# A change to a kernel

A Trainium2 kernel in raw Bass. Each change is traced through the code before it is run; then its result is given, and at the end why.

## The inputs

From the reference program:

~~~python
D_MODEL = 1024
BATCH = 1
SEQ = 2048
DEPTH = 1
CHUNK = 64
RMS_EPS = 1e-6
GDN_HEADS = 8
GDN_DK = 128
GDN_DV = 128
GDN_CONV = 4
SWA_HEADS = 16
SWA_KV_HEADS = 2
SWA_HEAD_DIM = 64
SWA_WINDOW = 128
SWA_BAND_CHUNKS = SWA_WINDOW // CHUNK
REL_BUCKETS = 32
REL_MAX_DIST = 128
GDN_QK_W = GDN_HEADS * GDN_DK
GDN_V_W = GDN_HEADS * GDN_DV
GDN_CONV_CH = 2 * GDN_QK_W + GDN_V_W
SWA_Q_W = SWA_HEADS * SWA_HEAD_DIM
SWA_KV_W = SWA_KV_HEADS * SWA_HEAD_DIM
IN_SPLITS = (GDN_QK_W, GDN_QK_W, GDN_V_W, GDN_HEADS, GDN_HEADS, GDN_V_W,
             SWA_Q_W, SWA_KV_W, SWA_KV_W, SWA_Q_W, D_MODEL, D_MODEL)
D_IN = sum(IN_SPLITS)
SPLIT_POINTS = tuple(int(v) for v in np.cumsum(IN_SPLITS)[:-1])
kernel_name = "hybrid_gdn_swa_sink_gated_merge"
_drawn_inputs = setup_inputs
def setup_inputs(seed: int = 0) -> dict:
    key = jax.random.key(seed)
    ks = jax.random.split(key, 14)
    f32 = jnp.float32
    nrm = jax.random.normal
    x = nrm(ks[0], (BATCH, SEQ, D_MODEL), f32)
    norm_w = 1.0 + 0.02 * nrm(ks[1], (DEPTH, D_MODEL), f32)
    w_in = nrm(ks[2], (DEPTH, D_MODEL, D_IN), f32) * D_MODEL ** -0.5
    conv_w = nrm(ks[3], (DEPTH, GDN_CONV, GDN_CONV_CH), f32) * GDN_CONV ** -0.5
    a_log = jnp.log(jax.random.uniform(ks[4], (DEPTH, GDN_HEADS), f32, minval=1.0, maxval=16.0))
    dt = jnp.exp(jax.random.uniform(ks[5], (DEPTH, GDN_HEADS), f32,
                                    minval=math.log(1e-3), maxval=math.log(1e-1)))
    dt_bias = dt + jnp.log(-jnp.expm1(-dt))
    gdn_norm_w = 1.0 + 0.02 * nrm(ks[6], (DEPTH, GDN_DV), f32)
    attn_sinks = nrm(ks[7], (DEPTH, SWA_HEADS), f32)
    w_o_a = nrm(ks[8], (DEPTH, GDN_V_W, D_MODEL), f32) * GDN_V_W ** -0.5
    w_o_b = nrm(ks[9], (DEPTH, SWA_Q_W, D_MODEL), f32) * SWA_Q_W ** -0.5
    w_out = nrm(ks[10], (DEPTH, D_MODEL, D_MODEL), f32) * D_MODEL ** -0.5
    rel_bias = 0.5 * nrm(ks[11], (REL_BUCKETS, SWA_HEADS), f32)
    final_norm_w = 1.0 + 0.02 * nrm(ks[12], (D_MODEL,), f32)
    return {"x": x, "norm_w": norm_w, "w_in": w_in, "conv_w": conv_w, "a_log": a_log,
            "dt_bias": dt_bias, "gdn_norm_w": gdn_norm_w, "attn_sinks": attn_sinks,
            "w_o_a": w_o_a, "w_o_b": w_o_b, "w_out": w_out, "rel_bias": rel_bias,
            "final_norm_w": final_norm_w}
def setup_inputs(seed=0):
    import zlib
    import numpy as np
    out = dict(_drawn_inputs(seed))
    spreads = {}
    factors = {'norm_w': 4.999, 'gdn_norm_w': 8.0, 'attn_sinks': 8.0, 'final_norm_w': 2.887}
    for name, (base, spread) in spreads.items():
        noise = np.random.default_rng([zlib.crc32(name.encode()), seed]).standard_normal(out[name].shape)
        drawn = base * np.exp(spread * noise) if base else spread * noise
        out[name] = __import__('jax').numpy.asarray(drawn.astype(out[name].dtype))
    for name, factor in factors.items():
        out[name] = (out[name] * factor).astype(out[name].dtype)
    return out
~~~

## The kernel

This version passes the check below. Parts that the changes do not touch are left out, as marked.

~~~python
from contextlib import ExitStack
import numpy as np
import concourse.bass as bass
from concourse import mybir
P = 128
D = 1024
KT = D // P
SEQ = 2048
TB = 512
NB = SEQ // TB
NT = TB // P
H = 8
CH = 64
NC = TB // CH
DH = 64
CONV = 4
TILE = KT * P
EPS = 1e-6
# ... lines 19 to 25 left out
SLOTS = 3
# ... lines 27 to 31 left out
IDENT, UPTO, AFTER, NEGSTRICT, ONES = range(5)
# ... lines 33 to 44 left out
USES = tile_uses()
USE = {use: n for n, use in enumerate(USES)}
WEIGHTS = list(dict.fromkeys((kind, i) for kind, _, i in USES))
WEIGHT = [WEIGHTS.index((kind, i)) for kind, _, i in USES]
# ... lines 49 to 61 left out
        self.eng, self.sem, self.base, self.k = eng, sem, base, 0
# ... lines 63 to 70 left out
def build_program(nc, x, w_tiles, norm_w, gdn_norm_w, decay_bias, step_const, bias, final_w, masks, saved, out):
    with ExitStack() as ctx:
        def sb(name, shape, dt=F32):
            return ctx.enter_context(nc.sbuf_tensor(name, shape, dt))
        def sem(name, n=None):
            if n is None:
                return ctx.enter_context(nc.semaphore(name))
            return [ctx.enter_context(nc.semaphore(f"{name}{i}")) for i in range(n)]
        hT_hi = sb("hT_hi", [P, KT, TB], F32R)
        hT_lo = sb("hT_lo", [P, KT, TB], F32R)
        oa_hi = sb("oa_hi", [P, H, TB], F32R)
        oa_lo = sb("oa_lo", [P, H, TB], F32R)
        ob_hi = sb("ob_hi", [P, H, TB], F32R)
        ob_lo = sb("ob_lo", [P, H, TB], F32R)
        w_raw = sb("w_raw", [P, 2, TILE])
        w_sl = sb("w_sl", [P, SLOTS, 2, TILE], F32R)
        area1 = sb("area1", [P, 7 * TB])
        area2 = sb("area2", [P, 15 * TB])
        kb = sb("kb", [P, CH + TB])
        vb = sb("vb", [P, CH + TB])
        vwin = sb("vwin", [P, NC, P])
        zraw = sb("zraw", [P, 3, CONV - 1 + TB])
        hist = sb("hist", [P, H, 3, CONV - 1])
        za = sb("za", [P, 2, TB])
        zb = sb("zb", [P, 2, TB])
# ... lines 96 to 101 left out
        mk = sb("mk", [P, 5, P])
        after_r = sb("after_r", [P, P], F32R)
# ... lines 104 to 106 left out
        fw = sb("fw", [P, D])
        bias_sb = sb("bias_sb", [P, 2, 2, P])
        stc = sb("stc", [P, 2, 3 * CONV + 1])
        nw = sb("nw", [P, KT])
        gnw = sb("gnw", [P, 1])
        db = sb("db", [P, 2, H])
        nea = sb("nea", [P, H])
        ba = sb("ba", [P, NT, 2 * H])
        pa = sb("pa", [P, 6, NT, H])
        sc_all = sb("sc_all", [P, 5, NT, H])
# ... lines 117 to 123 stand in the diff
        qo = sb("qo", [P, 2, NT])
        rqo = sb("rqo", [P, 2, NT])
        kn = sb("kn", [P, NT])
        rk2 = sb("rk2", [P, NT])
# ... lines 128 to 139 left out
        qkv = area1[:, 0:6 * TB].rearrange("p (r i t) -> p r i t", r=2, i=3)
        def scratch(i, n=1):
            return area2[:, i * TB:(i + n) * TB]
        def chunks(ap):
            return ap.rearrange("p (t c) -> p t c", t=NT)
        g_up = [gu[:, 0, :, :], gu[:, 1, :, :]]
        dec = chunks(scratch(1))
        dec_u = chunks(scratch(2))
        dec_n = chunks(scratch(3))
# ... lines 149 to 151 left out
        p_sb = [blocks(area2[:, 4 * TB:4 * TB + NT * CH]), blocks(area2[:, 4 * TB + NT * CH:5 * TB])]
        z_sb = p_sb[0]
        ptt = chunks(scratch(5))
        od = blocks(area2[:, 6 * TB:6 * TB + NT * CH])
        t11 = blocks(area2[:, 6 * TB + NT * CH:7 * TB])
        tt = chunks(scratch(8))
        junk_q, junk_k = chunks(scratch(4)), chunks(scratch(9))
        attn = dec
        kd = chunks(scratch(11))
        vr = chunks(scratch(12))
        o_sb = chunks(scratch(13))
        ez = [scratch(10), scratch(14)]
        lg = dec_n
        pts = dec_u
# ... lines 166 to 172 stand in the diff
        gate += [area1[:, i * TB:(i + 1) * TB] for i in (3, 4, 5)] + [scratch(i) for i in range(8, 15)]
        bank = [ctx.enter_context(nc.psum_tensor(f"bank{i}", [P, TB], F32)) for i in range(8)]
        def bch(i):
            return bank[i][:, :].rearrange("p (t c) -> p t c", t=NT)
        def pv(b):
            return b[:, 0:NT * CH].rearrange("p (t c) -> p t c", t=NT)
        const_in = sem("const_in")
        zeroed = sem("zeroed")
        const_ready = sem("const_ready")
        raw_in = sem("raw_in", 2)
        hi_ready = sem("hi_ready")
        lo_ready = sem("lo_ready")
        w_saved = sem("w_saved", SLOTS)
# ... lines 186 to 196 stand in the diff
        h_lo = sem("h_lo")
        ba_done = sem("ba_done")
        ba_read = sem("ba_read")
        vwin_t = sem("vwin_t")
# ... lines 201 to 215 left out
        ot_read = sem("ot_read")
# ... lines 217 to 272 left out
        x2_landed = sem("x2_landed")
        res_half = sem("res_half")
        res_ready = sem("res_ready")
        y_ssq = sem("y_ssq")
# ... lines 277 to 282 stand in the diff
        act_pro = sem("act_pro")
        DVE_PRO, DVE_HEAD, DVE_PROJ, ACT_PRO = 12, 20, 10, 3
        def after(eng, s, n):
            if n > 0:
                eng.wait_ge(s, n)
        block = ctx.enter_context(nc.Block())
        @block.sync
        def _(sp):
# ... lines 291 to 296 stand in the diff
                s, f = n % SLOTS, WEIGHT[n]
                if FRESH[n]:
                    sp.wait_ge(lo_ready, f + 1)
                    sp.dma_start(saved[f], w_sl[:, s, :, :].rearrange("p a n -> p (a n)").bitcast(F32)).then_inc(w_saved[s], 16)
                    if f + 2 < TILES:
                        load_raw(f + 2)
                else:
                    if FRESH[n - SLOTS]:
                        sp.wait_ge(w_saved[s], 16 * saves(n - SLOTS))
                    first = WEIGHT.index(f)
                    sp.wait_ge(w_saved[first % SLOTS], 16 * saves(first))
                    sp.wait_ge(tile_done, n - SLOTS + 1)
                    sp.dma_start(w_sl[:, s, :, :].rearrange("p a n -> p (a n)").bitcast(F32), saved[f]).then_inc(w_in[s], 16)
        @block.gpsimd
        def _(pool):
# ... lines 312 to 318 left out
            def low_part(n):
                f, s = WEIGHT[n], n % SLOTS
# ... lines 321 to 323 left out
            fresh = iter([n for n in range(len(USES)) if FRESH[n]])
            def low(count):
                for _ in range(count):
                    for n in [next(fresh, None)]:
                        if n is not None:
                            low_part(n)
            def power(dst, src, n, src_ready, value, ready):
                pool.wait_ge(src_ready, value)
                pool.tensor_tensor(dst, src, half[:, 0:n], ALU.pow).then_inc(ready, 1)
            def decays(h, n1):
                pool.wait_ge(sc_ready, n1)
                pool.wait_ge(g_split, (n1 - 1) // H + 1)
                for up, g in zip(g_up, (g_hi[:, :, :].bitcast(F32), g_lo[:, :, :])):
                    ins = pool.tensor_tensor(up, mk[:, UPTO:UPTO + 1, :].to_broadcast([P, NT, P]),
                                             g[:, :, h, None].to_broadcast([P, NT, P]), ALU.mult)
                ins.then_inc(gup_ready, 1)
            def head(h, n1, last):
                power(rk[:, :], ssk[:, :], NT, ssk_ready, n1, rk_ready)
                pool.wait_ge(dec_ready, n1)
                pool.tensor_tensor(dec_n, dec, mk[:, NEGSTRICT:NEGSTRICT + 1, :].to_broadcast([P, NT, P]),
# ... lines 344 to 346 left out
                    pool.wait_ge(dec_done, n1)
                    decays(h + 1, n1 + 1)
                low(2)
# ... lines 350 to 358 stand in the diff
                decays(0, b * H + 1)
                if b == 0:
                    low(SLOTS)
                for h in range(H):
                    head(h, b * H + h + 1, h == H - 1)
                low(GATE_TILES - FILL_GATES - SLOTS - 1)
                if b + 1 < NB:
# ... lines 366 to 383 stand in the diff
                if n >= SLOTS and FRESH[n - SLOTS]:
                    act.wait_ge(w_saved[s], 16 * saves(n - SLOTS))
                act.activation(w_sl[:, s, 0, :], w_raw[:, f % 2, :], ACT.Copy).then_inc(hi_ready, 1)
            def product(n):
                act.wait_ge(tile_done, n + 1)
            def rounds(n):
                return n + SLOTS < len(USES) and FRESH[n + SLOTS]
# ... lines 391 to 415 stand in the diff
                ch = Chain(act, act_pro, b * ACT_PRO)
                product(n)
                act.activation(ba_t, bank[bank_of(n)][:, :], ACT.Copy).then_inc(z_read[bank_of(n)], 1)
# ... lines 419 to 421 left out
                ch.inc(act.activation(kb[:, 0:CH], kb[:, TB:TB + CH], ACT.Copy))
                ch.link(act.activation(vb[:, 0:CH], vb[:, TB:TB + CH], ACT.Copy))
                product(n + 1)
                act.activation(kb[:, CH:CH + TB], bank[bank_of(n + 1)][:, :], ACT.Copy).then_inc(z_read[bank_of(n + 1)], 1)
                refill(n + 1)
                yield
                act.wait_ge(pre_exp, b1)
# ... lines 429 to 431 left out
                act.activation(vb[:, CH:CH + TB], bank[bank_of(n + 2)][:, :], ACT.Copy).then_inc(z_read[bank_of(n + 2)], 1)
                act.wait_ge(sp_in, b1)
# ... lines 434 to 436 left out
                for v, bk in enumerate((7, 6)):
                    act.wait_ge(vwin_t, b * 2 + v + 1)
                    act.activation(vwin[:, v * NT:(v + 1) * NT, :], bch(bk), ACT.Copy).then_inc(vwin_ready, 1)
                yield
                act.wait_ge(cums, b1)
                act.activation(sc_all[:, EGC:ETAIL + 1, :, :].rearrange("p q t h -> p (q t h)"),
                               bank[7][:, 0:3 * NT * H], ACT.Exp).then_inc(ecums, 1)
                assert ch.k == ACT_PRO
                yield
            def project(b, h):
                par, n1, n = h % 2, b * H + h + 1, USE["head", b, h * HEAD_TILES]
# ... lines 448 to 450 left out
                act.dma_start(bias_sb[:, par, :, :], bias[n1 - 1]).then_inc(step_in, 16)
# ... lines 452 to 454 left out
                def conv_in(i):
                    bk = bank_of(n + i)
                    product(n + i)
                    act.activation(zraw[:, i, CONV - 1:], bank[bk][:, :], ACT.Copy).then_inc(z_read[bk], 1)
# ... lines 459 to 477 left out
                bk = bank_of(n + 3)
# ... lines 479 to 481 left out
                act.activation(qbd[DH:P, :, CH:P], zq[DH:P], ACT.Copy, scale=DH ** -0.5).then_inc(z_read[bk], 1)
# ... lines 483 to 487 left out
                for i in (3, 4):
                    product(n + i + 1)
                    act.wait_ge(silu_ready[i - 2], n1)
                    act.activation(ez[i % 2], bank[bank_of(n + i + 1)][:, :], ACT.Tanh, scale=0.5).then_inc(tanh_z[i], 1)
                    refill(n + i + 1)
                    yield
            def gates(b, js):
                for j in js:
                    n = USE["gate", b, j]
                    product(n)
                    act.activation(gate[j], bank[bank_of(n)][:, :], ACT.Tanh, scale=0.5).then_inc(z_read[bank_of(n)], 1)
# ... lines 499 to 506 left out
            def head(par, n1, fill):
                n4, n6 = ((n1 - 1) * i for i in (NT, LEVELS + 1))
                sc = scs[:, par, :, :]
                def squares(dst, src, ready, i, junk):
                    act.wait_ge(tr_done[i], n1)
                    for t in range(NT):
                        ins = act.activation(junk[:, t, :], src[:, t, :], ACT.Square,
                                             accum_out=dst[:, t:t + 1])
# ... lines 515 to 519 left out
                def p_copy(l):
                    act.wait_ge(p_done, n6 + (l + 1))
                    if l:
                        act.activation(p_sb[l % 2], pv(bank[5]), ACT.Copy).then_inc(p_ready, 1)
                    else:
                        for lo, hi in HALVES:
                            act.activation(p_sb[0][lo:hi], bch(5)[lo:hi, :, lo:hi], ACT.Copy)
                        act.activation(od[CH:P], bch(5)[CH:P, :, 0:CH], ACT.Copy).then_inc(p_ready, 1)
# ... lines 528 to 546 left out
                def softmax_exp(g):
                    act.wait_ge(nmx_ready[g], n1)
                    for t in range(NT):
                        act.activation(lg[:, t, :], lg[:, t, :], ACT.Exp, bias=nmx[:, t:t + 1],
                                       accum_out=psum_row[:, t:t + 1])
                    act.activation(esink[:, :], nmx[:, :], ACT.Exp, bias=sink).then_inc(exp_ready[g], 1)
                def probs_copy(g):
                    act.wait_ge(prt_done[g], n1)
                    act.activation(pts, bch(4), ACT.Copy).then_inc(pts_ready[g], 1)
# ... lines 556 to 562 left out
                act.activation(t11[0:CH], bch(7)[0:CH, :, 0:CH], ACT.Copy).then_inc(t11_ready, 1)
                def state(t):
# ... lines 565 to 568 left out
                    act.activation(y_sb[:, t % 2, :], bank[5][:, 0:P], ACT.Copy).then_inc(y_ready, 1)
# ... lines 570 to 588 left out
            pro = prologue(0)
            next(pro)
            next(pro)
            next(pro)
            first = project(0, 0)
            next(first)
            next(pro)
            next(first)
            next(first)
            next(pro)
            for _ in first:
                pass
            for b in range(NB):
                b1 = b + 1
                for h in range(H):
                    gen = project(b, h + 1) if h + 1 < H else last_fill(b)
                    def fill(n):
                        for _ in range(n):
                            next(gen, None)
                    head(h % 2, b * H + h + 1, fill)
                more = b + 1 < NB
                if more:
                    act.wait_ge(ot_done, b1 * H)
                    load_x(b1)
                for j in range(FILL_GATES, GATE_TILES):
                    for _ in gates(b, (j,)):
# ... lines 615 to 620 stand in the diff
                        h_high(b1, 2 * c + 1)
                    n = USE["ya", b, c]
                    if rounds(n):
                        product(n)
                        refill(n)
                if more:
                    act.wait_ge(xt_done, (b + 2) * KT)
                act.dma_start(y_out, x[b]).then_inc(x2_landed, 16)
                for c in range(KT):
                    n = USE["yb", b, c]
# ... lines 631 to 634 left out
                    act.activation(oa_hi[:, c, :], gate[2 * c], ACT.Copy, scale=0.5).then_inc(m_hi, 1)
                pro = prologue(b1) if more else iter(())
                next(pro, None)
                next(pro, None)
                next(pro, None)
                for i in range(OUT_TILES):
                    n = USE["out", b, i]
                    if rounds(n):
                        product(n)
# ... lines 644 to 661 stand in the diff
            def copy(dst, src):
                return dve.tensor_scalar(dst, src, 1.0, None, ALU.mult)
            def norm_x(j):
# ... lines 665 to 696 stand in the diff
                dve.wait_ge(ba_done, b1)
                dve.tensor_copy(ba[:, :, :], bch(6)[:, :, 0:2 * H]).then_inc(ba_read, 1)
                dve.wait_ge(ba_read, b1)
                y = pa[:, 0, :, :]
                ch.inc(dve.tensor_tensor(y, ba[:, :, H:2 * H], db[:, 1:2, :].to_broadcast([P, NT, H]), ALU.add))
# ... lines 702 to 704 left out
                dve.wait_ge(exps, b1)
                e, w = pa[:, 3, :, :], pa[:, 4, :, :]
                dve.tensor_scalar(w, e, 1.0, None, ALU.add).then_inc(sp_in, 1)
                dve.wait_ge(sp_in, b1)
                ch.link(dve.tensor_scalar(pa[:, 5, :, :], w, -1.0, None, ALU.add))
# ... lines 710 to 713 left out
                ch.link(dve.tensor_tensor(y, y, e, ALU.add))
                ch.link(dve.tensor_scalar(pa[:, 2, :, :], pa[:, 2, :, :], 1.0, None, ALU.add))
                ch.link(dve.reciprocal(sc_all[:, BETA, :, :], pa[:, 2, :, :]))
                dve.wait_ge(lns, b1)
                ch.link(dve.tensor_tensor(y, y, pa[:, 1, :, :], ALU.add))
                dve.tensor_tensor(sc_all[:, G, :, :], y, nea[:, None, :].to_broadcast([P, NT, H]), ALU.mult).then_inc(g_ready, 1)
                dve.wait_ge(g_ready, b1)
# ... lines 721 to 727 left out
            def project(b, h):
                par, n1, hh, n = h % 2, b * H + h + 1, h, USE["head", b, h * HEAD_TILES]
                ch = Chain(dve, dve_proj, (n1 - 1) * DVE_PROJ)
                def silu(i, z, dst, ready):
                    dve.wait_ge(tanh_z[i], n1)
                    dve.scalar_tensor_tensor(dst, ez[i % 2], 1.0, z, ALU.add, ALU.mult).then_inc(ready, 1)
                    yield
                after(dve, head_dve_done, n1 - 2)
                after(dve, ot_done, n1 - 2)
                if h:
                    scalars(b, h)
                ch.inc(copy(zraw[:, :, 0:CONV - 1], hist[:, hh, :, :]))
                dve.wait_ge(step_in, n1 * 32)
                for i in range(3):
                    dve.wait_ge(z_read[bank_of(n + i)], reads_before(n + i) + 1)
                    ch.sync()
                    acc = qkv[:, par, i, :]
                    ch.inc(dve.tensor_scalar(acc, zraw[:, i, 0:TB], stc[:, par, CONV * i:CONV * i + 1], None, ALU.mult))
                    yield
                    for k in range(1, CONV):
                        ch.sync()
                        ins = dve.scalar_tensor_tensor(acc, zraw[:, i, k:k + TB], stc[:, par, CONV * i + k:CONV * i + k + 1],
                                                       acc, ALU.mult, ALU.add)
                        if k < CONV - 1:
                            ch.inc(ins)
                            yield
                        else:
                            ins.then_inc(conv_ready[i], 1)
                    if i == 2:
                        copy(hist[:, hh, :, :], zraw[:, :, TB:TB + CONV - 1]
                             ).then_inc(zraw_free, 1)
                        dve.wait_ge(zraw_free, n1)
                    yield
                    yield from silu(i, acc, acc, silu_ready[i])
                for i, dst in ((3, za), (4, zb)):
                    slot = bank_of(n + i + 1)
                    yield from silu(i, bank[slot][:, :], dst[:, par, :], z_read[slot])
                assert ch.k == DVE_PROJ, ch.k
            def head(b, hh, fill):
# ... lines 767 to 775 left out
                dve.tensor_scalar(ssk[:, :], ssq[:, 1, :], 4 * EPS, None, ALU.add).then_inc(ssk_ready, 1)
# ... lines 777 to 804 left out
                def level(l):
# ... lines 806 to 808 left out
                    if l > 1:
                        dve.wait_ge(tt_ready, n5 + l - 1)
                        dve.tensor_tensor(ptt[:, :, CH:P], bch(6)[:, :, CH:P], ptt[:, :, CH:P], ALU.add).then_inc(tt_ready, 1)
# ... lines 812 to 834 left out
                def quotient(g):
# ... lines 836 to 838 left out
                    dve.tensor_tensor(lg, lg, rden[:, :, None].to_broadcast([P, NT, P]), ALU.mult).then_inc(prob_ready[g], 1)
                def gated(g):
# ... lines 841 to 843 left out
                    dve.tensor_tensor(zb[:, par, part], bank[3][:, 0:NT * CH], zb[:, par, part], ALU.mult).then_inc(pv_read[g], 1)
# ... lines 845 to 863 left out
                for t in range(NT):
# ... lines 865 to 871 left out
                    dve.scalar_tensor_tensor(s_cur[:, (t + 1) % 2, :], s_cur[:, t % 2, :], sc[:, EGL, t:t + 1], bank[6][:, 0:P],
                                             ALU.mult, ALU.add).then_inc(s_ready, 1)
                    dve.wait_ge(ay_done, n4 + (t + 1))
                    dve.wait_ge(o1_ready, n4 + (t + 1))
                    dve.tensor_tensor(o_sb[:, t, :], bank[7][:, 0:P], o1_sb[:, t % 2, :], ALU.add).then_inc(o_ready, 1)
# ... lines 877 to 887 left out
                dve.tensor_scalar(qo[:, 1, :], qo[:, 1, :], 1.0 / (P * P), EPS, ALU.mult, ALU.add).then_inc(qo_ready, 1)
# ... lines 889 to 896 left out
                dve.tensor_tensor(o_sb, o_sb, fo[:, :, None].to_broadcast([P, NT, P]), ALU.mult).then_inc(on_ready, 1)
# ... lines 898 to 901 left out
                dve.scalar_tensor_tensor(zat, bank[4][:, :], gnw[:, 0:1], zat, ALU.mult, ALU.mult).then_inc(ot_read, 1)
                dve.wait_ge(ot_read, n1)
# ... lines 904 to 913 left out
            for b in range(NB):
                b1 = b + 1
                more = b + 1 < NB
                for h in range(H):
                    gen = project(b, h + 1) if h + 1 < H else iter(())
                    def fill(n):
                        for _ in range(n):
                            next(gen, None)
                    head(b, h, fill)
                if more:
                    norm_x(b1)
                for c in range(KT):
                    if more and c < KT // 2:
                        h_scaled(b1, 2 * c)
                        h_scaled(b1, 2 * c + 1)
                    n, g = USE["ya", b, c], USE["gate", b, 2 * c]
                    dve.wait_ge(z_read[bank_of(g)], reads_before(g) + 1)
                    dve.wait_ge(tile_done, n + 1)
                    dve.scalar_tensor_tensor(gate[2 * c], gate[2 * c], 1.0, bank[bank_of(n)][:, :], ALU.add, ALU.mult
                                             ).then_inc(z_read[bank_of(n)], 1)
                    if more and c < KT // 2:
                        h_low(b1, 2 * c)
                        h_low(b1, 2 * c + 1)
# ... lines 937 to 940 left out
                for c in range(KT):
                    n, g = USE["yb", b, c], USE["gate", b, 2 * c + 1]
                    dve.wait_ge(z_read[bank_of(g)], reads_before(g) + 1)
                    dve.wait_ge(tile_done, n + 1)
                    dve.scalar_tensor_tensor(gate[2 * c + 1], gate[2 * c + 1], 1.0, bank[bank_of(n)][:, :], ALU.add, ALU.mult
                                             ).then_inc(z_read[bank_of(n)], 1)
                    dve.wait_ge(z_read[bank_of(n)], reads_before(n) + 1)
                    dve.tensor_tensor(gate[2 * c], gate[2 * c], gate[2 * c + 1], ALU.add).then_inc(merged_ready, 1)
                    dve.wait_ge(merged_ready, b * KT + c + 1)
                    if c:
                        merged_low(c - 1)
                merged_low(KT - 1)
                if more:
# ... lines 954 to 968 stand in the diff
                for t in range(NT):
                    ins = dve.scalar_tensor_tensor(y_out[:, t, :], y_out[:, t, :], sty[:, 4 + t:5 + t], fw[:, :], ALU.mult, ALU.mult)
                ins.then_inc(y_ready2, 1)
                for _ in first:
                    pass
        @block.tensor
        def _(pe):
            def split_mm(dst, a_hi, a_lo, b_hi, b_lo, first, last):
                pe.matmul(dst, a_hi, b_hi, start=first, stop=False)
                pe.matmul(dst, a_hi, b_lo, start=False, stop=False)
                return pe.matmul(dst, a_lo, b_hi, start=False, stop=last)
            def weights(n):
                if FRESH[n]:
# ... lines 982 to 1009 stand in the diff
                pe.wait_ge(z_read[bank_of(USE["pro", b, 2])], reads_before(USE["pro", b, 2]) + 1)
                pe.wait_ge(ba_read, b + 1)
                for g, bk in enumerate((7, 6)):
                    for t in range(NT):
                        c = (g * NT + t) * CH
                        ins = pe.transpose(bank[bk][:, t * P:(t + 1) * P], vb[:, c:c + P], ident)
                    ins.then_inc(vwin_t, 1)
            def beta_decay(b):
                pe.wait_ge(z_read[bank_of(USE["pro", b, 0])], reads_before(USE["pro", b, 0]) + 1)
                pe.wait_ge(h32_ready, (b + 1) * KT)
                for t in range(NT):
                    ins = pe.transpose(bank[6][:, t * P:(t + 1) * P], ba_t[:, t * P:(t + 1) * P], ident)
                ins.then_inc(ba_done, 1)
            def sum_decays(b):
# ... lines 1024 to 1026 left out
                for i, m in enumerate((UPTO, ONES, AFTER)):
                    ins = pe.matmul(bank[7][:, i * NT * H:(i + 1) * NT * H], mk[:, m, :], gs, start=True, stop=True)
                ins.then_inc(cums, 1)
            def project(b, h):
                for k in range(HEAD_TILES):
                    yield from gemm_steps(USE["head", b, h * HEAD_TILES + k], hT_hi, hT_lo)
            def gates(b):
                for j in range(FILL_GATES):
                    yield from gemm_steps(USE["gate", b, j], hT_hi, hT_lo)
            def head(b, par, n1, fill):
# ... lines 1037 to 1044 left out
                pe.matmul(bank[5][:, :], after_r[:, :], g_up[0].rearrange("p t c -> p (t c)"), start=True, stop=False)
                pe.matmul(bank[5][:, :], after_r[:, :], g_up[1].rearrange("p t c -> p (t c)"), start=False, stop=True
# ... lines 1047 to 1142 left out
                for t in range(NT):
                    c = slice(t * P, (t + 1) * P)
                    pe.wait_ge(s_ready if t else s0_ready, n4 + t if t else n1)
                    pe.matmul(bank[5][:, 0:P], k[:, c], s_cur[:, t % 2, :], start=True, stop=True).then_inc(ks_done, 1)
# ... lines 1147 to 1150 left out
                    pe.matmul(bank[2][:, 0:P], q[:, c], s_cur[:, t % 2, :], start=True, stop=True).then_inc(qs_done, 1)
# ... lines 1152 to 1155 left out
                    pe.matmul(bank[5][:, 0:P], tt[:, t, :], r_sb[:, :], start=True, stop=True).then_inc(y_done, 1)
# ... lines 1157 to 1160 left out
                    pe.matmul(bank[6][:, 0:P], kd[:, t, :], y_sb[:, t % 2, :], start=True, stop=True).then_inc(ds_done, 1)
                    if t:
                        pe.wait_ge(o_ready, n4 + t)
                    pe.matmul(bank[7][:, 0:P], attn[:, t, :], y_sb[:, t % 2, :], start=True, stop=True).then_inc(ay_done, 1)
# ... lines 1165 to 1168 left out
                pe.wait_ge(o1_ready, n4 + NT)
                pe.wait_ge(pv_read[1], n1)
                pe.wait_ge(pts_ready[1], n1)
                pe.wait_ge(on_ready, n1)
# ... lines 1173 to 1187 stand in the diff
                if i == KT - 1:
                    values_window(0)
                elif i == 2 * KT - 1:
                    sum_decays(0)
            for b in range(NB):
                more = b + 1 < NB
# ... lines 1194 to 1196 left out
                for h in range(H):
                    gen = project(b, h + 1) if h + 1 < H else gates(b)
                    def fill(n):
                        for _ in range(n):
                            next(gen, None)
                    head(b, h % 2, b * H + h + 1, fill)
# ... lines 1203 to 1215 stand in the diff
                if more:
                    n = USE["pro", b + 1, 0]
                    pe.wait_ge(h_hi, (b + 2) * KT)
                    pe.wait_ge(h_lo, (b + 2) * KT)
                    gemm(n, hT_hi, hT_lo)
                    gemm(n + 1, hT_hi, hT_lo)
                    beta_decay(b + 1)
                    gemm(n + 2, hT_hi, hT_lo)
                for half_n in range(2):
                    for q in range(NT):
                        n = USE["out", b, half_n * NT + q]
                        s = n % SLOTS
                        weights(n)
                        if half_n == 0:
                            pe.wait_ge(m_hi, b * KT + 2 * q + 2)
                            pe.wait_ge(m_lo, b * KT + 2 * q + 2)
                        for t in range(NT):
                            if half_n and q == 0 and t == 0 and more:
                                pe.wait_ge(vwin_ready, (b + 2) * 2)
                                pe.wait_ge(ecums, b + 2)
                            if half_n and q == 0 and t == 2:
                                pe.wait_ge(res_half, b + 1)
                            for kk in range(2):
                                k = 2 * q + kk
                                c = slice(t * P, (t + 1) * P)
# ... lines 1241 to 1246 stand in the diff
                                values_window(b + 1)
                            elif q == 1:
                                sum_decays(b + 1)
                if more:
                    for _ in project(b + 1, 0):
                        pass
OUT_BANKS = ((2, 3, 4, 5), (6, 7, 2, 3))
# ... lines 1254 to 1260 left out
def kernel(x, norm_w, w_in, conv_w, a_log, dt_bias, gdn_norm_w, attn_sinks, w_o_a, w_o_b, w_out, rel_bias, final_norm_w):
# ... lines 1262 to 1268 left out
    at = np.cumsum([0, D, D, D, H, H, D, D, 2 * DH, 2 * DH, D, D, D])
# ... lines 1270 to 1274 left out
    pair = np.arange(D).reshape(2, H, DH).transpose(1, 0, 2).reshape(-1)
    qb, z_b, wob = qb[:, pair], z_b[:, pair], w_o_b[0][pair]
    ba_w = np.concatenate([b_a, a_a, np.zeros((D, P - 2 * H), f32)], axis=1)
# ... lines 1278 to 1284 left out
    for n in range(2):
        for q in range(NT):
            m = w_out[0][2 * q * P:(2 * q + 2) * P, n * TB:(n + 1) * TB]
            tiles.append(m.reshape(2, P, TB).transpose(1, 0, 2).reshape(P, TILE))
# ... lines 1289 to 1294 left out
    bias = np.empty((NB, H, P, 2, P), f32)
# ... lines 1296 to 1298 left out
    bias = bias.reshape(NB * H, P, 2, P)
# ... lines 1300 to 1303 left out
    ins = {
        "x": xb,
        "w_tiles": w_tiles,
        "norm_w": norm_w[0].reshape(KT, P).T,
        "gdn_norm_w": gdn_norm_w[0][:, None],
        "decay_bias": np.broadcast_to(np.stack([a_log[0], dt_bias[0]])[None], (P, 2, H)),
# ... lines 1310 to 1326 left out
~~~

## The check

Each version is built for the chip and then run in the instruction-level simulator with its race detector on. The run must end, and the outputs must be finite and agree with the reference within bounds. A version can fail by a data race, a semaphore race, a deadlock, NaN or inf, wrong values, a read of memory that it has not written, or a refusal by the build. The simulator fills memory that was never written with NaN and refuses most reads of bytes that still belong to an earlier tile.

## Change 1, to the kernel above

~~~diff
--- before.py
+++ after.py
@@ -117,7 +117,7 @@
         scs = sb("scs", [P, 2, 5, NT])
         half = sb("half", [P, 8])
         st4 = sb("st4", [P, 12])
-        sty = sb("sty", [P, 12])
+        sty = sb("sty", [P, 16])
         ssq = sb("ssq", [P, 2, NT])
         ssk = sb("ssk", [P, NT])
         rk = sb("rk", [P, NT])
@@ -166,7 +166,10 @@
         x_sb = area2[:, 0:8 * TB].rearrange("p (t c) -> p t c", t=NT)
         y_out = x_sb
         junk_y = area2[:, 8 * TB:10 * TB]
-        junk_x = zraw[:, :, :].rearrange("p i t -> p (i t)")[:, 0:D]
+        zflat = zraw[:, :, :].rearrange("p i t -> p (i t)")
+        junk_x = zflat[:, 0:D]
+        diag_x = chunks(zflat[:, 0:TB])
+        rstd_x = zflat[:, D:D + TB]
         h32 = [za[:, 1, :], zb[:, 1, :]]
         ba_t = zraw[:, :, :].rearrange("p i t -> p (i t)")[:, 0:TB]
         gate = [area1[:, i * TB:(i + 1) * TB] for i in (0, 1, 2, 6)] + [za[:, 0, :], zb[:, 0, :]]
@@ -186,11 +189,14 @@
         w_in = sem("w_in", SLOTS)
         tile_done = sem("tile_done")
         z_read = sem("z_read", 2)
-        x_landed = sem("x_landed")
+        x_landed = sem("x_landed", NT)
+        fw_in = sem("fw_in")
         x_ssq = sem("x_ssq")
         x_mean = sem("x_mean")
         x_rstd = sem("x_rstd")
-        x_normed = sem("x_normed")
+        x_diag = sem("x_diag")
+        bc_done = sem("bc_done")
+        bc_ready = sem("bc_ready")
         xt_done = sem("xt_done")
         h32_ready = sem("h32_ready")
         h_hi = sem("h_hi")
@@ -277,6 +283,14 @@
         y_mean = sem("y_mean")
         y_rstd = sem("y_rstd")
         y_ready2 = sem("y_final")
+        out_part = sem("out_part")
+        half_added = sem("half_added")
+        row_added = sem("row_added")
+        row_ssq = sem("row_ssq")
+        row_sum = sem("row_sum")
+        row_mean = sem("row_mean")
+        row_rstd = sem("row_rstd")
+        row_final = sem("row_final")
         y_stored = sem("y_stored")
         dve_init, dve_pro, dve_proj, dve_head = sem("dve_init"), sem("dve_pro"), sem("dve_proj"), sem("dve_head")
         dve_out = sem("dve_out")
@@ -291,6 +305,8 @@
             def load_raw(f):
                 after(sp, lo_ready, f - 1)
                 sp.dma_start(w_raw[:, f % 2, :], w_tiles[f]).then_inc(raw_in[f % 2], 16)
+            for t in (2, 3):
+                sp.dma_start(x_sb[:, t, :], x[0][:, t, :]).then_inc(x_landed[t], 16)
             load_raw(0)
             load_raw(1)
             for n in range(len(USES)):
@@ -350,9 +366,9 @@
                 power(rqo[:, :, :].rearrange("p a t -> p (a t)"), qo[:, :, :].rearrange("p a t -> p (a t)"), 2 * NT,
                       qo_ready, n1, rqo_ready)
                 low(2)
+            power(st4[:, 4:8], st4[:, 8:12], NT, x_mean, 1, x_rstd)
             low(SLOTS)
-            power(st4[:, 4:8], st4[:, 8:12], NT, x_mean, 1, x_rstd)
-            pool.wait_ge(const_in, 16 * 6)
+            pool.wait_ge(const_in, 16 * 4)
             low(HEAD_TILES)
             for b in range(NB):
                 after(pool, y_stored, b * 16)
@@ -366,18 +382,21 @@
                     power(st4[:, 4:8], st4[:, 8:12], NT, x_mean, b + 2, x_rstd)
                 if b == 0:
                     low(TILES)
-                power(sty[:, 4:8], sty[:, 8:12], NT, y_mean, b + 1, y_rstd)
+                if b + 1 < NB:
+                    power(sty[:, 4:8], sty[:, 8:12], NT, y_mean, b + 1, y_rstd)
+                else:
+                    for t in range(NT):
+                        power(sty[:, 4 + t:5 + t], sty[:, 8 + t:9 + t], 1, row_mean, t + 1, row_rstd)
         @block.scalar
         def _(act):
-            def load_x(j):
-                act.dma_start(x_sb, x[j]).then_inc(x_landed, 16)
-            load_x(0)
+            def load_x(j, ts=range(NT)):
+                for t in ts:
+                    act.dma_start(x_sb[:, t, :], x[j][:, t, :]).then_inc(x_landed[t], 16)
+            load_x(0, (0, 1))
             act.dma_start(mk[:, :, :], masks).then_inc(const_in, 16)
             act.dma_start(nw[:, :], norm_w).then_inc(const_in, 16)
             act.dma_start(gnw[:, :], gdn_norm_w).then_inc(const_in, 16)
             act.dma_start(db[:, :, :], decay_bias).then_inc(const_in, 16)
-            act.dma_start(bias_sb[:, 0, :, :], bias[0]).then_inc(const_in, 16)
-            act.dma_start(fw[:, :], final_w).then_inc(const_in, 16)
             def high_part(n):
                 f, s = WEIGHT[n], n % SLOTS
                 act.wait_ge(raw_in[f % 2], 16 * (f // 2 + 1))
@@ -391,25 +410,31 @@
             def refill(n):
                 if rounds(n):
                     high_part(n + SLOTS)
-            for n in range(SLOTS):
-                high_part(n)
             def square_x(j):
-                act.wait_ge(x_landed, (j + 1) * 16)
                 after(act, zraw_free, j * H)
                 for t in range(NT):
+                    act.wait_ge(x_landed[t], (j + 1) * 16)
                     act.activation(junk_x, x_sb[:, t, :], ACT.Square, accum_out=st4[:, t:t + 1]).then_inc(x_ssq, 1)
                     act.wait_ge(x_ssq, j * NT + (t + 1))
+            def rstd_rows(j):
+                act.wait_ge(bc_done, j + 1)
+                act.activation(rstd_x, bank[7][:, :], ACT.Copy).then_inc(bc_ready, 1)
             def h_high(j, k):
                 if j:
                     act.wait_ge(tile_done, USE["gate", j - 1, GATE_TILES - 1] + 1)
                 act.wait_ge(h32_ready, j * KT + k + 1)
                 act.activation(hT_hi[:, k, :], h32[k % 2], ACT.Copy).then_inc(h_hi, 1)
             square_x(0)
-            act.wait_ge(const_in, 16 * 6)
+            high_part(0)
+            high_part(1)
+            rstd_rows(0)
+            for k in range(KT):
+                h_high(0, k)
+            high_part(2)
+            act.wait_ge(const_in, 16 * 4)
             act.wait_ge(zeroed, 6)
             act.activation(nea[:, :], db[:, 0, :], ACT.Exp).then_inc(const_ready, 1)
-            for k in range(KT):
-                h_high(0, k)
+            act.dma_start(fw[:, :], final_w).then_inc(fw_in, 16)
             def prologue(b):
                 n = USE["pro", b, 0]
                 b1 = b + 1
@@ -615,6 +640,8 @@
                         pass
                     if more and j == FILL_GATES + 2:
                         square_x(b1)
+                if more:
+                    rstd_rows(b1)
                 for c in range(KT):
                     if more and c < KT // 2:
                         h_high(b1, 2 * c)
@@ -644,18 +671,31 @@
                         refill(n)
                     if i < 2:
                         next(pro, None)
+                if not more:
+                    for t in range(NT):
+                        act.wait_ge(half_added, t + 1)
+                        act.activation(junk_y[:, 0:TB], y_out[:, t, 0:TB], ACT.Square, accum_out=sty[:, 12 + t:13 + t]).then_inc(row_ssq, 1)
+                        act.wait_ge(row_ssq, t + 1)
+                    for t in range(NT):
+                        act.wait_ge(row_added, t + 1)
+                        act.activation(junk_y[:, TB:D], y_out[:, t, TB:D], ACT.Square, accum_out=sty[:, t:t + 1]).then_inc(row_ssq, 1)
+                        act.wait_ge(row_ssq, NT + t + 1)
+                    for t in range(NT):
+                        act.wait_ge(row_final, t + 1)
+                        act.dma_start(out[b][:, t, :], y_out[:, t, :]).then_inc(y_stored, 16)
+                    break
                 act.wait_ge(res_ready, b1)
                 for t in range(NT):
                     act.activation(junk_y, y_out[:, t, :], ACT.Square, accum_out=sty[:, t:t + 1]).then_inc(y_ssq, 1)
                     act.wait_ge(y_ssq, b * NT + (t + 1))
-                first = project(b1, 0) if more else iter(())
+                first = project(b1, 0)
                 for _ in range(4):
                     next(first, None)
                 act.wait_ge(y_ready2, b1)
                 act.dma_start(out[b], y_out).then_inc(y_stored, 16)
                 for _ in first:
                     pass
-            act.wait_ge(y_stored, NB * 16)
+            act.wait_ge(y_stored, (NB - 1 + NT) * 16)
         @block.vector
         def _(dve):
             dve.wait_ge(zeroed, 6)
@@ -665,32 +705,32 @@
                 dve.wait_ge(x_ssq, (j + 1) * NT)
                 dve.tensor_scalar(st4[:, 8:12], st4[:, 0:4], 1.0 / D, EPS, ALU.mult, ALU.add).then_inc(x_mean, 1)
                 dve.wait_ge(x_rstd, j + 1)
-                for t in range(NT):
-                    ins = dve.tensor_scalar(x_sb[:, t, :], x_sb[:, t, :], st4[:, 4 + t:5 + t], None, ALU.mult)
-                ins.then_inc(x_normed, 1)
+                dve.tensor_tensor(diag_x, mk[:, IDENT:IDENT + 1, :].to_broadcast([P, NT, P]),
+                                  st4[:, 4:8, None].to_broadcast([P, NT, P]), ALU.mult).then_inc(x_diag, 1)
             def h_scaled(j, k):
                 kk = j * KT + k
                 dve.wait_ge(xt_done, kk + 1)
+                dve.wait_ge(bc_ready, j + 1)
                 if k >= 2:
                     dve.wait_ge(h_hi, kk - 1)
                     dve.wait_ge(h_lo, kk - 1)
-                dve.tensor_scalar(h32[k % 2], bank[2 + k % 6][:, :], nw[:, k:k + 1], None, ALU.mult).then_inc(h32_ready, 1)
+                dve.scalar_tensor_tensor(h32[k % 2], bank[2 + k % 5][:, :], nw[:, k:k + 1], rstd_x, ALU.mult, ALU.mult).then_inc(h32_ready, 1)
             def h_low(j, k):
                 kk = j * KT + k
                 dve.wait_ge(h_hi, kk + 1)
                 dve.wait_ge(h32_ready, kk + 1)
                 dve.tensor_tensor(hT_lo[:, k, :], h32[k % 2], hT_hi[:, k, :].bitcast(F32), ALU.subtract).then_inc(h_lo, 1)
+            dve.wait_ge(const_in, 16 * 4)
+            dve.tensor_scalar(after_r[:, :], mk[:, AFTER, :], 1.0, None, ALU.mult).then_inc(dve_init, 1)
             norm_x(0)
-            dve.wait_ge(const_in, 16 * 6)
-            dve.wait_ge(const_ready, 1)
-            dve.tensor_scalar(nea[:, :], nea[:, :], -1.0, None, ALU.mult).then_inc(dve_init, 1)
-            dve.wait_ge(dve_init, 1)
-            dve.tensor_scalar(after_r[:, :], mk[:, AFTER, :], 1.0, None, ALU.mult).then_inc(dve_init, 1)
             for k in range(0, KT, 2):
                 h_scaled(0, k)
                 h_scaled(0, k + 1)
                 h_low(0, k)
                 h_low(0, k + 1)
+            dve.wait_ge(const_ready, 1)
+            dve.tensor_scalar(nea[:, :], nea[:, :], -1.0, None, ALU.mult).then_inc(dve_init, 1)
+            dve.wait_ge(dve_init, 2)
             def prologue(b):
                 b1 = b + 1
                 ch = Chain(dve, dve_pro, b * DVE_PRO)
@@ -954,15 +994,49 @@
                     prologue(b1)
                     scalars(b1, 0)
                 dve.wait_ge(x2_landed, b1 * 16)
+                if not more:
+                    def add(t, half_n, added):
+                        half_row = y_out[:, t, half_n * TB:(half_n + 1) * TB]
+                        dve.tensor_tensor(half_row, bank[OUT_BANKS[half_n][t]][:, :], half_row, ALU.add).then_inc(added, 1)
+                    def mean(t):
+                        dve.wait_ge(row_ssq, NT + t + 1)
+                        dve.tensor_tensor(sty[:, t:t + 1], sty[:, t:t + 1], sty[:, 12 + t:13 + t], ALU.add).then_inc(row_sum, 1)
+                        dve.wait_ge(row_sum, t + 1)
+                        dve.tensor_scalar(sty[:, 8 + t:9 + t], sty[:, t:t + 1], 1.0 / D, EPS, ALU.mult, ALU.add).then_inc(row_mean, 1)
+                    def final(t):
+                        dve.wait_ge(row_rstd, t + 1)
+                        dve.scalar_tensor_tensor(y_out[:, t, :], y_out[:, t, :], sty[:, 4 + t:5 + t], fw[:, :], ALU.mult, ALU.mult
+                                                 ).then_inc(row_final, 1)
+                    dve.wait_ge(fw_in, 16)
+                    dve.wait_ge(tile_done, USE["out", b, NT - 1] + 1)
+                    for t in range(NT):
+                        add(t, 0, half_added)
+                        if t == 1:
+                            dve.wait_ge(half_added, 2)
+                    for t in range(NT):
+                        if t < NT - 1:
+                            dve.wait_ge(out_part, t + 1)
+                        else:
+                            dve.wait_ge(tile_done, USE["out", b, 2 * NT - 1] + 1)
+                        add(t, 1, row_added)
+                        if t:
+                            mean(t - 1)
+                        if t > 1:
+                            final(t - 2)
+                    mean(NT - 1)
+                    final(NT - 2)
+                    final(NT - 1)
+                    break
                 for half_n in range(2):
                     dve.wait_ge(tile_done, USE["out", b, half_n * NT + NT - 1] + 1)
                     for t in range(NT):
                         half_row = y_out[:, t, half_n * TB:(half_n + 1) * TB]
                         ins = dve.tensor_tensor(half_row, bank[OUT_BANKS[half_n][t]][:, :], half_row, ALU.add)
                     ins.then_inc(res_ready if half_n else res_half, 1)
-                first = project(b1, 0) if more else iter(())
+                first = project(b1, 0)
                 for _ in range(4):
                     next(first, None)
+                dve.wait_ge(fw_in, 16)
                 dve.wait_ge(y_ssq, b1 * NT)
                 dve.tensor_scalar(sty[:, 8:12], sty[:, 0:4], 1.0 / D, EPS, ALU.mult, ALU.add).then_inc(y_mean, 1)
                 dve.wait_ge(y_rstd, b1)
@@ -982,28 +1056,31 @@
                     pe.wait_ge(lo_ready, WEIGHT[n] + 1)
                 else:
                     pe.wait_ge(w_in[n % SLOTS], 16 * loads(n))
-            def gemm_steps(n, v_hi, v_lo, arriving=False):
+            def gemm_steps(n, v_hi, v_lo):
                 s, bk = n % SLOTS, bank_of(n)
                 weights(n)
                 after(pe, z_read[bk], reads_before(n))
                 for k in range(KT):
-                    if arriving:
-                        pe.wait_ge(h_hi, k + 1)
-                        pe.wait_ge(h_lo, k + 1)
                     c = slice(k * P, (k + 1) * P)
                     last = split_mm(bank[bk][:, :], w_sl[:, s, 0, c], w_sl[:, s, 1, c], v_hi[:, k, :], v_lo[:, k, :], k == 0, k == KT - 1)
                     if k == KT - 1:
                         last.then_inc(tile_done, 1)
                     yield
-            def gemm(n, v_hi, v_lo, arriving=False):
-                for _ in gemm_steps(n, v_hi, v_lo, arriving):
+            def gemm(n, v_hi, v_lo):
+                for _ in gemm_steps(n, v_hi, v_lo):
                     pass
             ident = mk[:, IDENT, :]
+            def rstd_broadcast(j):
+                pe.wait_ge(x_diag, j + 1)
+                pe.matmul(bank[7][:, :], mk[:, ONES, :], diag_x.rearrange("p t c -> p (t c)"), start=True, stop=True
+                          ).then_inc(bc_done, 1)
             def transpose_x(j, k):
-                bk = 2 + k % 6
-                if k >= 6:
-                    pe.wait_ge(h32_ready, j * KT + k - 5)
+                bk = 2 + k % 5
+                if k >= 5:
+                    pe.wait_ge(h32_ready, j * KT + k - 4)
                 for t in range(NT):
+                    if k == 0:
+                        pe.wait_ge(x_landed[t], (j + 1) * 16)
                     ins = pe.transpose(bank[bk][:, t * P:(t + 1) * P], x_sb[:, t, k * P:(k + 1) * P], ident)
                 ins.then_inc(xt_done, 1)
             def values_window(b):
@@ -1173,15 +1250,23 @@
                 for t in range(NT):
                     ins = pe.transpose(bch(4)[:, t, :], o_sb[:, t, :], ident)
                 ins.then_inc(ot_done, 1)
-            pe.wait_ge(const_in, 16 * 6)
+            pe.wait_ge(const_in, 16 * 4)
             pe.wait_ge(zeroed, 6)
-            pe.wait_ge(x_normed, 1)
-            pe.wait_ge(dve_init, 2)
+            for k in range(5):
+                transpose_x(0, k)
+            rstd_broadcast(0)
+            pe.wait_ge(dve_init, 1)
+            n = USE["pro", 0, 0]
+            pair = (gemm_steps(n, hT_hi, hT_lo), gemm_steps(n + 1, hT_hi, hT_lo))
             for k in range(KT):
-                transpose_x(0, k)
-            n = USE["pro", 0, 0]
-            gemm(n, hT_hi, hT_lo, True)
-            gemm(n + 1, hT_hi, hT_lo)
+                if k < KT - 5:
+                    transpose_x(0, k + 5)
+                pe.wait_ge(h_hi, k + 1)
+                pe.wait_ge(h_lo, k + 1)
+                for steps in pair:
+                    next(steps)
+            for steps in pair:
+                next(steps, None)
             beta_decay(0)
             gemm(n + 2, hT_hi, hT_lo)
             for i, _ in enumerate(project(0, 0)):
@@ -1203,13 +1288,13 @@
                 for j in range(FILL_GATES, GATE_TILES):
                     gemm(USE["gate", b, j], hT_hi, hT_lo)
                     if more and j == GATE_TILES - 2:
-                        pe.wait_ge(x_normed, b + 2)
-                        for k in range(6):
+                        for k in range(5):
                             transpose_x(b + 1, k)
+                        rstd_broadcast(b + 1)
                 pe.wait_ge(head_dve_done, (b + 1) * H)
                 for c in range(KT):
                     gemm(USE["ya", b, c], oa_hi, oa_lo)
-                    if more and c in (1, 2):
+                    if more and c < KT - 5:
                         transpose_x(b + 1, c + 5)
                 for c in range(KT):
                     gemm(USE["yb", b, c], ob_hi, ob_lo)
@@ -1241,6 +1326,8 @@
                                 wc = slice(kk * TB, (kk + 1) * TB)
                                 ins = split_mm(bank[OUT_BANKS[half_n][t]][:, :], oa_hi[:, k, c], oa_lo[:, k, c],
                                                w_sl[:, s, 0, wc], w_sl[:, s, 1, wc], k == 0, k == KT - 1)
+                            if not more and half_n and q == NT - 1 and t < NT - 1:
+                                ins.then_inc(out_part, 1)
                         ins.then_inc(tile_done, 1)
                         if more and half_n == 0:
                             if q == 0:
~~~

### Trace

1. The hunks, in order.
 - `sty` grows from 12 to 16 columns.
 - `zflat` views over `zraw`: `junk_x` 0:1024, `diag_x` 0:512, `rstd_x` 1024:1536.
 - `x_landed` becomes NT semaphores; `fw_in`, `x_diag`, `bc_done`, `bc_ready` are new; `x_normed` goes.
 - New tail semaphores: `out_part`, `half_added`, and the `row_*` family.
 - SP loads x tiles 2 and 3.
 - Pool: the first `power` moves ahead of `low(SLOTS)`, `const_in` is 64, and the last batch gets per-row powers.
 - ACT: split x loads, four constant loads, reordered start, `rstd_rows`, a last-batch tail of squares and stores.
 - DVE: `diag_x`, `h_scaled` with `rstd_x`, reordered init, last-batch tail, `fw_in` wait.
 - PE: `rstd_broadcast` into bank 7, transposes over banks 2 to 6, an interleaved first pair of gemms, `out_part`.

2. Do the `zraw` views collide? `zraw` has 3*515 = 1545 columns, so `rstd_x` ends at 1536, in bounds. `diag_x` lies over `junk_x`; DVE writes it after `dve.wait_ge(x_ssq, (j + 1) * NT)`, so all four squares are complete. PE reads it after `x_diag`. ACT overwrites it as `ba_t` only after `bc_done` and a later `product(n)`. `rstd_x` is read by `h_scaled`; conv copies 1 and 2 overwrite columns from 518 on, but ACT has by then passed `h32_ready` for k = 7 in `h_high`. For j > 0, `after(act, zraw_free, j * H)` covers the older conv readers. Closed.

3. Constant counts. `const_in` is now raised by mk, nw, gnw and db: 64, matching every changed wait. Is `bias_sb[:, 0]` still loaded? `act.dma_start(bias_sb[:, par, :, :], bias[n1 - 1]).then_inc(step_in, 16)` stands in `project`, and DVE waits `step_in, n1 * 32` from n1 = 1. `fw` is loaded later and both DVE branches wait `fw_in, 16` before using it.

4. Does the Pool `power` moved to the front read `half` too early? It waits `x_mean`, which DVE raises after its own `dve.wait_ge(zeroed, 6)`. If `half` is among the memsets counted there (those lines are left out), the chain through DVE orders it.

5. Startup for a deadlock. ACT: squares, `high_part(0)`, `high_part(1)`, then waits `bc_done` 1. PE: transposes k = 0..4 into banks 2..6 with no reuse wait, then waits `x_diag` 1. DVE reaches `x_diag` through `x_mean`, and Pool's `x_rstd` now comes before any weight work. Pool then does low parts 0 and 1, enough for `weights(0)` and `weights(1)`; low part 2 waits for `high_part(2)`, which comes after eight `h_high`. PE's loop at k = 0 transposes 5 into bank 2 after `h32_ready` >= 1, at k = 1 transposes 6 after >= 2, at k = 2 transposes 7 after >= 3. DVE's `h_scaled(2)` needs `h_hi` and `h_lo` >= 1, already produced. The last `h_high` (k = 7) needs `h_scaled(7)` and `xt_done` 8, given at PE trip 2. Nothing there needs tile 2, so no cycle. The two accumulation groups interleave, but the code gives two `z_read` banks, and the `tile_done` increments stay in PE order.

6. Is bank 7 safe? Banks for k are `2 + k % 5`: 2,3,4,5,6,2,3,4, never 7. `rstd_broadcast` writes 512 fp32 columns, one full bank. ACT reads it after `bc_done`. The next PE users (`values_window`, `OUT_BANKS[1]`) come after `h_hi` has been waited for, which follows `h32_ready`, which follows `bc_ready`. `h_scaled` has one PSUM tensor input and one SBUF tensor, so it satisfies the rule of at most one PSUM tensor input stated in the Trainium skill, "PSUM — Partial Sum Buffer".

7. Batch transition, j = 1. ACT squares at gate `FILL_GATES + 2`, DVE runs `norm_x(1)` before its ya loop, and PE broadcasts after gate `GATE_TILES - 2`. Trips c = 0,1,2 transpose 5,6,7, waiting `h32_ready` 9,10,11. DVE supplies 9 and 10 at c = 0 and 11 at c = 1. The x reload into `x_sb` waits `xt_done, (b + 2) * KT`. No cycle and no overlap.

8. Last-batch tail, b = 3, `more` false. DVE waits `fw_in`, then `tile_done` for out tile 3 (the end of half 0). It runs `add(0, 0, half_added)`, `add(1, 0, half_added)`, `dve.wait_ge(half_added, 2)`, then adds 2 and 3. `add` increments only the semaphore passed in. Next comes `dve.wait_ge(out_part, 1)`.
 PE meanwhile enters half 1 with banks (6, 7, 2, 3). At q = 0, t = 0 and t = 1 use banks 6 and 7. At t = 2 the unchanged lines stand: `if half_n and q == 0 and t == 2:` / `pe.wait_ge(res_half, b + 1)`, a wait for 4. This wait has no `more` condition, so it is issued in the last batch too.

9. Who raises `res_half` to 4? The printed producer is `ins.then_inc(res_ready if half_n else res_half, 1)`, one per batch, at half 0. The new branch for `not more` ends in `break` before that loop. So it runs for b = 0, 1, 2 and leaves `res_half` at 3. Could the wait after t == 1 stand in for it? `dve.wait_ge(half_added, 2)` is only a wait on DVE, and here it carries no increment; nothing follows it that touches `res_half`. Could an omitted line supply the fourth? The previous version reached exactly NB = 4 from this one statement, matching `b + 1` each time. An extra hidden increment would have let PE overwrite banks 2 and 3 before they were read. The printed lines show no other source.

10. Consequence. PE stops at `res_half` >= 4 with `res_half` = 3. `out_part` is incremented only at q = 3 of the same half, so DVE stops at `out_part` >= 1. ACT finishes the four half-0 squares on `half_added`, then stops at `row_added` >= 1. Pool stops at `row_mean` >= 1. No engine left can move, whatever the timing.

11. The rest of the tail, briefly. `sty` columns: 0:4 second-half sums, 12:16 first-half sums, 8:12 means, 4:8 rstd, all disjoint. The final count `(NB - 1 + NT) * 16` = 112 matches three whole stores and four row stores. `final(t)` waits `row_rstd` t + 1, reached after `mean(t)`. These counts agree, but the tail is never reached past the half-0 adds.

12. Weighing. Startup, bank rotation and the `zraw` overlays close in steps 2 to 7. The one fault is the missing `res_half` increment in the last batch. It is certain on every schedule, and no earlier data race or uninitialised read was found. The forecast is a hang in the last batch's output projection.

Verdict before the run: it deadlocks (chance of passing: 4 in 100).

### Result

The version failed with a data race.

~~~text
PsumBankConflict: PSUM bank conflict (core 0): PE WRITE(bank4) and the earlier DVE READ(bank4) both use PSUM bank 4, partitions 0-31, and nothing orders them: the earlier instruction is DVE instruction #747 and engine PE is only synchronized with DVE instructions through #746.
Prior Instruction I-7847 : DVE TensorScalarPtr wait:S[z_read1]>=25 out=[dt.float32@za_set+512:[[1024, 128], [1, 512]]] in=[dt.float32@bank4_set:[[512, 128], [1, 512]], dt.float32@gnw_set:[[1, 128], [1, 1]], dt.float32@za_set+512:[[1024, 128], [1, 512]]] op0=AluOpType.mult reverse0=False op1=AluOpType.mult reverse1=False apply_transpose=False is_tensor_scalar_addr=False is_scalar_tensor_tensor=True is_tensor_tensor_scan=False negate_second_output=False  update:S[ot_read]++1
Current Instruction I-16952 :  PE Matmult out=[dt.float32@bank4_set:[[512, 128], [1, 128]]] in=[dt.float32@mk_set:[[640, 128], [1, 128]], dt.float32@area2_set+256:[[7680, 128], [1, 128]]] start_tensor_calc=True stop_tensor_calc=True is_transpose=True tile_size=(128, 128) tile_position=(0, 0) 
~~~

## Trying a fix

PE's I-16952 reads `area2_set+256`, so it is `transpose_x(b + 1, 2)` at t = 0, into bank 2 + 2 = 4. DVE's I-7847, #747, reads bank 4 and raises `ot_read`: a head's last `scalar_tensor_tensor`. PE knows only #746. The change dropped `pe.wait_ge(x_normed, b + 2)`; `x_diag` is now waited for only inside `rstd_broadcast`, after five transposes, and `x_landed` proves nothing about DVE. The repair can order all five banks after the heads: DVE raises `x_diag` after head 7's `ot_read` wait and after `x_ssq`, so that wait goes first. `h32_ready` covers the later transposes; startup has no older readers. The same kind of slip stands in step 9: `res_half` lacks its fourth increment. Banks 2 and 3 need the first two adds, hence `half_added` 2.

~~~diff
--- before.py
+++ after.py
@@ -1289,4 +1289,5 @@
                     gemm(USE["gate", b, j], hT_hi, hT_lo)
                     if more and j == GATE_TILES - 2:
+                        pe.wait_ge(x_diag, b + 2)
                         for k in range(5):
                             transpose_x(b + 1, k)
@@ -1320,5 +1321,5 @@
                                 pe.wait_ge(ecums, b + 2)
                             if half_n and q == 0 and t == 2:
-                                pe.wait_ge(res_half, b + 1)
+                                pe.wait_ge(res_half if more else half_added, b + 1 if more else 2)
                             for kk in range(2):
                                 k = 2 * q + kk
~~~

The early wait restores the old order, and nothing that leads to this count of `x_diag` waits for these five transposes, so it adds no cycle. In the last batch PE resumes after adds 0 and 1; increments 3 and 4 of `half_added` follow DVE's own wait for 2, so the count is safe. No tile or count grows. The tail has never run, and a fault in its row squares, powers or stores may still appear, but its printed counts agree. Chance of passing: 80 in 100.

The patched version passed the check.

The run confirms that both hunks together pass the check; neither was tested alone, and the patched version was not run on a chip. The first cures the race but orders more than needed: transposes 0 to 4 of a later batch now wait for the whole `x_ssq`, `x_rstd`, `x_diag` chain, and so lose an overlap with it that the change allowed. A wait there for `ot_read` of `(b + 1) * H` would order the reported read. "`x_landed` proves nothing about DVE" is false: the reload follows `ot_done`, which follows DVE's `on_ready`, just not the `ot_read` read.

## Why change 1 failed

The deciding rule comes from the message and from the Trainium skill's "PSUM — Partial Sum Buffer": TensorE and VectorE must be ordered per bank and quadrant. Before the change `x_normed`, raised in `norm_x(b1)` after all heads and after `dve.wait_ge(ot_read, n1)`, gave that order.

An overlap on a chip raises `PSUM_COLLISION` with wrong data, and an early write alone would destroy the head's output. How often timing would expose it is not run.

The trace in hindsight. Step 7 went wrong. It ended "No cycle and no overlap" after checking `h32_ready` counts, transposes 5 to 7 and the x reload, but never asked who last read banks 2 to 6 before transposes 0 to 4. Step 1 noted that `x_normed` goes, yet no step listed what its wait had ordered. Step 12's "The one fault is the missing `res_half` increment" was therefore false, as was its claim that bank rotation closes, and its finding no earlier race rested on this gap.

Step 2 left out that DVE's `copy(zraw[:, :, 0:CONV - 1], ...)` also writes columns 1030 to 1032 of `rstd_x`; DVE has waited for its own `h32_ready` in `h_low` by then, so this does no harm.

The hang of steps 8 to 10 follows from the printed code: `res_half` ends at 3 against a wait for 4. It lies after the race and was not run by itself. The patched version does not have it: PE waits `half_added` 2 in the last batch instead.

To carry over. When a change removes a cross-engine wait because its data dependence has gone, list every PSUM bank read or written after it and find what still orders the other engines' last accesses, reads and writes alike, to the same quadrants of that bank. Do the same for SBUF bytes that either side writes. A DMA triggered by PE's own semaphore does not cover a later DVE read.
